# A change to a kernel

A Trainium2 kernel in Tile. Each change is traced through the code before it is run; then its result is given, and at the end why.

## The inputs

From the reference program:

~~~python
D_MODEL = 1024
BATCH = 1
SEQ = 512
DEPTH = 1
DEC_BATCH = 1
DEC_SEQ = 256
PAST_LEN = 128
RWKV_HEADS = 8
RWKV_HEAD_DIM = 64
RWKV_WIDTH = RWKV_HEADS * RWKV_HEAD_DIM
DECAY_LORA = 64
ICLR_LORA = 64
GATE_LORA = 128
RET_HEADS = 4
RET_HEAD_DIM = 128
RET_WIDTH = RET_HEADS * RET_HEAD_DIM
RET_CHUNK = 128
ROPE_BASE = 10000.0
D_FF = 2816
RWKV_COLS = 3 * RWKV_WIDTH + DECAY_LORA + ICLR_LORA + GATE_LORA
RET_COLS = 4 * RET_WIDTH
IN_COLS = RWKV_COLS + RET_COLS + 2 * D_MODEL
ALPHA = (2.0 * DEPTH) ** 0.25
BETA = (8.0 * DEPTH) ** -0.25
LN_EPS = 1e-5
RWKV_GN_EPS = 64e-5
RET_GN_EPS = 1e-6
F32 = jnp.float32
kernel_name = 'hybrid_rwkv7_retention_macaron_encoder'
_first_inputs = setup_inputs
_narrow_inputs = setup_inputs
~~~

The reference program's inputs, by name, type and shape:

~~~text
x_prompt: float32 [1, 512, 1024]
x_sample: float32 [1, 256, 1024]
ffn1_up: float32 [1, 1024, 5632]
ffn1_down: float32 [1, 2816, 1024]
ln1_g: float32 [1, 1024]
ln1_b: float32 [1, 1024]
w_in: float32 [1, 1024, 5888]
shift_prev: float32 [1, 1792]
shift_next: float32 [1, 1792]
rwkv_w0: float32 [1, 2, 512]
rwkv_w2: float32 [1, 2, 64, 512]
rwkv_a0: float32 [1, 2, 512]
rwkv_a2: float32 [1, 2, 64, 512]
rwkv_g2: float32 [1, 128, 512]
rwkv_k_k: float32 [1, 512]
rwkv_k_a: float32 [1, 512]
rwkv_r_k: float32 [1, 8, 64]
rwkv_lnx_g: float32 [1, 512]
rwkv_lnx_b: float32 [1, 512]
w_branch_a: float32 [1, 512, 1024]
w_branch_b: float32 [1, 512, 1024]
w_out: float32 [1, 1024, 1024]
ln2_g: float32 [1, 1024]
ln2_b: float32 [1, 1024]
ffn2_up: float32 [1, 1024, 5632]
ffn2_down: float32 [1, 2816, 1024]
ln3_g: float32 [1, 1024]
ln3_b: float32 [1, 1024]
~~~

## The kernel

This version passes the check below. Parts that the changes do not touch are left out, as marked.

~~~python
from contextlib import ExitStack
import numpy as np
import concourse.bass as bass
import concourse.tile as tile
from concourse import mybir
F32 = mybir.dt.float32
F32R = mybir.dt.float32r
BF16 = mybir.dt.bfloat16
AF = mybir.ActivationFunctionType
ALU = mybir.AluOpType
AX = mybir.AxisListType
PSUM = bass.MemoryType.PSUM
DRAM = bass.MemoryType.DRAM
P = 128
D = 1024
KT = D // P
TP, TS = 512, 256
T = TP + TS
SEGS = ((0, TP), (TP, T))
FF = 2816
NF = FF // P
W = 512
NFT = W // P
NH = 64
C = 64
NC = T // C
RH = 4
ALPHA = 2.0 ** 0.25
LN_EPS = 1e-5
# ... lines 30 to 35 stand in the diff
NV = 112
class Builder:
    def __init__(self, ctx, tc, I, O, dbg=None):
# ... lines 39 to 45 stand in the diff
    def nm(self, s):
        self.n += 1
        return f"{s}{self.n}"
    def psum(self, ctx, **bufs):
        self.pb = bufs
        self.ps = ctx.enter_context(self.tc.tile_pool(name=self.nm("ps"), bufs=1, space=PSUM))
    def pool(self, ctx, name, bufs):
        return ctx.enter_context(self.tc.tile_pool(name=self.nm(name), bufs=bufs))
    def b3(self, s, pool=None):
        return (pool or self.bp).tile([P, T], F32, tag="b3", name=self.nm(s))
    def mmps(self):
        return self.ps.tile([P, T], F32, tag="mm", name=self.nm("mm"), bufs=self.pb["mm"])
    def bank(self, tag="pc"):
        return self.ps.tile([P, 512], F32, tag=tag, name=self.nm(tag), bufs=self.pb[tag])
    def small(self, w, x):
        out = []
        for a, b in SEGS:
            ps = self.bank()[:, :b - a]
            self.nc.tensor.matmul(ps, w, x[:, a:b], start=True, stop=True)
            out.append((a, b, ps))
        return out
    def dump(self, key, ap, dst=None):
        if key in self.dbg:
            self.nc.sync.dma_start(self.dbg[key] if dst is None else dst(self.dbg[key]), ap)
    def load(self, name, shape, pool=None):
        t = (pool or self.const).tile(shape, F32, name=self.nm(name))
        self.nc.sync.dma_start(t, self.I[name])
        return t
    def consts(self):
# ... lines 75 to 77 left out
        for i, v in enumerate((4 * LN_EPS, LN_EPS, 64e-5, 1e-6)):
# ... lines 79 to 83 left out
        self.ident = self.load("ident", [P, P])
        self.bones = self.load("bones", [P, P])
        self.bmean = self.const.tile([P, P], F32, name="bmean")
        nc.scalar.mul(self.bmean, self.bones, 1.0 / NH)
        self.mask = self.load("mask", [P, 1, 2, C])
        self.flip = self.load("flip", [C, C])
        self.vm = self.const.tile([P, 14], F32, name="vm")
        nc.vector.tensor_tensor(out=self.vm, in0=vec[:, V_SP:V_SP + 14], in1=vec[:, V_SN:V_SN + 14], op=ALU.add)
        nc.vector.tensor_scalar(self.vm, self.vm, -1.0, 1.0, ALU.mult, ALU.add)
        self.ka1 = self.const.tile([P, 4], F32, name="ka1")
        nc.vector.tensor_scalar(self.ka1, vec[:, V_KA:V_KA + 4], -1.0, 1.0, ALU.mult, ALU.add)
# ... lines 95 to 98 left out
    def wtile(self, src, dims):
        nc = self.nc
        n = dims[0] * dims[1]
        raw = self.wp.tile([P, D], F32, tag="wr", name=self.nm("wr"))[:, :n]
        hi = self.wp.tile([P, D], F32R, tag="wh", name=self.nm("wh"))[:, :n]
        lo = self.wp.tile([P, D], F32R, tag="wl", name=self.nm("wl"))[:, :n]
        nc.sync.dma_start(raw.rearrange("p (a b) -> p a b", b=dims[1]), src)
        nc.scalar.copy(hi, raw)
        nc.vector.tensor_tensor(out=lo, in0=raw, in1=hi.bitcast(F32), op=ALU.subtract)
        return tuple(t.rearrange("p (a b) -> p a b", b=dims[1]) for t in (hi, lo))
    def split(self, src, hi, lo):
        self.nc.scalar.copy(hi, src)
        self.nc.vector.tensor_tensor(out=lo, in0=src, in1=hi.bitcast(F32), op=ALU.subtract)
    def mm3(self, ps, wt, xs, segs=SEGS):
        wh, wl = wt
        n = len(xs)
        for k, (xh, xl) in enumerate(xs):
            for i, (w, x) in enumerate(((wh, xh), (wh, xl), (wl, xh))):
                for a, b in segs:
                    o = ps[a, b] if isinstance(ps, dict) else ps[:, a:b]
                    self.nc.tensor.matmul(o, w[:, k], x[:, a:b], start=(k == 0 and i == 0),
                                          stop=(k == n - 1 and i == 2))
    def mmf(self, ps, w, x, segs=SEGS):
        for a, b in segs:
            self.nc.tensor.matmul(ps[:, a:b], w, x[:, a:b], start=True, stop=True)
    def proj(self, i):
        ps = self.mmps()
        self.mm3(ps, self.wtile(self.I["w_in"][i], (KT, P)), self.xs)
        return ps
    def xpair(self):
        h = self.xp.tile([P, T], F32R, tag="xh", name=self.nm("xh"))
        l = self.xp.tile([P, T], F32R, tag="xl", name=self.nm("xl"))
        return h, l
    def rsqrt(self, p, eps, o, t):
        nc = self.nc
        nc.scalar.activation(o, p, AF.Ln, bias=eps)
        nc.scalar.activation(o, o, AF.Exp, scale=-0.5)
        nc.vector.tensor_tensor(out=t, in0=o, in1=o, op=ALU.mult)
        nc.vector.scalar_tensor_tensor(out=t, in0=p, scalar=eps, in1=t, op0=ALU.add, op1=ALU.mult)
        nc.vector.scalar_tensor_tensor(out=o, in0=t, scalar=3.0, in1=o, op0=ALU.subtract, op1=ALU.mult)
    def layer_norm(self, pool, z, idx, eps_i, xs, seg, out=None):
        nc = self.nc
        g0 = V_LN[idx]
        a, b = seg
        n = b - a
        t2 = lambda s: pool.tile([P, TP], F32, tag="ln" + s, name=self.nm("ln"))[:, :n]
        acc, rs, tmp = t2("a"), t2("r"), t2("t")
        nc.vector.tensor_tensor(out=acc, in0=z[0][:, a:b], in1=z[1][:, a:b], op=ALU.add)
        for k in range(2, KT):
            nc.vector.tensor_tensor(out=acc, in0=acc, in1=z[k][:, a:b], op=ALU.add)
        mean = self.bank()[:, :n]
        nc.tensor.matmul(mean, self.ones, acc, start=True, stop=True)
        acc2 = t2("a")
        for k in range(KT):
            nc.vector.tensor_tensor(out=z[k][:, a:b], in0=z[k][:, a:b], in1=mean, op=ALU.subtract)
            dst = t2("s") if k else acc2
            nc.scalar.activation(dst, z[k][:, a:b], AF.Square)
            if k:
                nc.vector.tensor_tensor(out=acc2, in0=acc2, in1=dst, op=ALU.add)
        var = self.bank()[:, :n]
        nc.tensor.matmul(var, self.ones, acc2, start=True, stop=True)
        self.rsqrt(var, self.eps[:, eps_i:eps_i + 1], rs, tmp)
        for k in range(KT):
            zk = z[k][:, a:b]
            nc.vector.scalar_tensor_tensor(out=zk, in0=zk, scalar=-0.5, in1=rs, op0=ALU.mult, op1=ALU.mult)
            nc.scalar.activation(zk, zk, AF.Identity, bias=self.vcol(g0 + 8 + k), scale=self.vcol(g0 + k))
            if xs is not None:
                self.split(zk, xs[k][0][:, a:b], xs[k][1][:, a:b])
            if out is not None:
                nc.sync.dma_start(out[:, k, a:b], zk)
    def ffn(self, z, xs, up, down, after):
# ... lines 170 to 174 left out
        with ExitStack() as ctx:
            hp = self.pool(ctx, "hp", 9)
            hs = {}
            def do_up(j):
                pg = self.mmps()
# ... lines 180 to 182 left out
                pu = self.mmps()
                self.mm3(pu, self.wtile(up[j, :, 1], (KT, P)), xs)
                nc.vector.tensor_tensor(out=s, in0=s, in1=pu, op=ALU.mult)
                h = hp.tile([P, T], F32R, tag="hh", name=self.nm("hh"))
                l = hp.tile([P, T], F32R, tag="hl", name=self.nm("hl"))
                self.split(s, h, l)
                hs[j] = (h, l)
            def do_down(ci, segs=SEGS):
                ch = chunks[ci]
                a, b = segs[0][0], segs[-1][1]
                for n in range(KT):
                    ps = self.mmps()
                    self.mm3(ps, self.wtile(down[n, :, ch[0]:ch[-1] + 1], (len(ch), P)), [hs[j] for j in ch], segs)
                    if ci == 0:
                        nc.vector.scalar_tensor_tensor(out=z[n], in0=z[n], scalar=2.0 * ALPHA, in1=ps,
                                                       op0=ALU.mult, op1=ALU.add)
                    else:
                        nc.vector.tensor_tensor(out=z[n][:, a:b], in0=z[n][:, a:b], in1=ps[:, a:b], op=ALU.add)
            for ci, ch in enumerate(chunks):
                for q, j in enumerate(ch):
# ... lines 203 to 205 left out
            for seg in SEGS:
                do_down(len(chunks) - 1, (seg,))
                after(seg)
    def rope(self, ps, hi, lo):
        nc = self.nc
        sw, t = self.b3("sw", self.rb), self.b3("rt", self.rb)
        nc.scalar.copy(sw[0:NH], ps[NH:P])
        nc.scalar.copy(sw[NH:P], ps[0:NH])
        for a, b in SEGS:
            nc.vector.tensor_tensor(out=t[:, a:b], in0=ps[:, a:b], in1=self.cos[:, :b - a], op=ALU.mult)
            nc.vector.tensor_tensor(out=sw[:, a:b], in0=sw[:, a:b], in1=self.sin[:, :b - a], op=ALU.mult)
        nc.vector.tensor_tensor(out=t, in0=t, in1=sw, op=ALU.add)
        self.split(t, hi, lo)
    def ret_pools(self, ctx):
        rp = self.rp = self.pool(ctx, "rp", 1)
        self.rb = self.pool(ctx, "rb", 3)
        self.cos = self.load("cos", [P, TP], rp)
        self.sin = self.load("sin", [P, TP], rp)
    def ret_values(self, hp):
        nc, I, rp = self.nc, self.I, self.rp
# ... lines 226 to 229 left out
        for kh in range(2):
            i = 22 + 2 * hp
            src = I["w_in"][i:i + 2, :, 4 * kh:4 * kh + 4].rearrange("w p k c -> p w k c")
# ... lines 233 to 238 left out
            ws.append((wh, wl))
        for tt in range(6):
            if tt % 3 == 0:
                pv.append(self.mmps())
            dst = pv[tt // 3][:, (tt % 3) * 256:(tt % 3) * 256 + 256]
            ts = slice(tt * P, tt * P + P)
            for k in range(KT):
                xh, xl = self.xs[k]
                wh, wl = ws[k // 4]
                for q, (x, w) in enumerate(((xh, wh), (xh, wl), (xl, wh))):
                    nc.tensor.matmul(dst, x[:, ts], w[:, :, k % 4], start=(k == 0 and q == 0),
                                     stop=(k == KT - 1 and q == 2))
            if tt % 3 < 2:
                continue
            g = tt // 3
            v = self.b3("v", self.rb)
            nc.scalar.copy(v, pv[g])
            mu = rp.tile([P, 6, 1], F32, tag="mu", name=self.nm("mu"))
            v3 = v.rearrange("p (a e) -> p a e", e=P)
            nc.vector.tensor_reduce(out=mu, in_=v3, op=ALU.add, axis=AX.X)
            nc.vector.tensor_scalar(mu, mu, 1.0 / P, None, ALU.mult)
            nc.vector.tensor_tensor(out=v3, in0=v3, in1=mu.to_broadcast([P, 6, P]), op=ALU.subtract)
            sl = slice(3 * g, 3 * g + 3)
            self.split(v.rearrange("p (a e) -> p a e", e=256), vh[:, sl], vl[:, sl])
        self.rv = (vh, vl)
        yield
    def ret_seq(self, yd):
        nc, I, rp = self.nc, self.I, self.rp
        for h in range(RH):
            if h % 2 == 0:
                yield from self.ret_values(h // 2)
            hc = slice(h % 2 * P, h % 2 * P + P)
            vh, vl = (t[:, :, hc] for t in self.rv)
            qk = []
            for part in range(2):
                hi = rp.tile([P, T], F32R, tag=f"qh{part}", name=self.nm("qh"))
                lo = rp.tile([P, T], F32R, tag=f"ql{part}", name=self.nm("ql"))
                self.rope(self.proj(14 + 4 * part + h), hi, lo)
                qk.append((hi, lo))
                yield
            (qh, ql), (kh, kl) = qk
            G = rp.tile([P, RET_W], F32, tag="G", name=self.nm("G"))
            nc.sync.dma_start(G, I["ret"][h])
            sh = rp.tile([P, 5 * TP], F32R, tag="sh", name=self.nm("sh"))
            sl = rp.tile([P, 5 * TP], F32R, tag="sl", name=self.nm("sl"))
            at = lambda a, j, n: slice(4 * a + j * n, 4 * a + j * n + n)
            segs = lambda j: [(a, b) for a, b in SEGS if a + j * P < b]
            for j in range(TP // P):
                sp_ = self.mmps()
                for a, b in segs(j):
                    js = slice(a + j * P, a + j * P + P)
                    for q, (k, x) in enumerate(((kh, qh), (kh, ql), (kl, qh))):
                        nc.tensor.matmul(sp_[:, a:b], k[:, js], x[:, a:b], start=(q == 0), stop=(q == 2))
                s = self.b3("s", self.rb)
                g0 = RET_OFF - j * P
                for a, b in segs(j):
                    nc.vector.tensor_tensor(out=s[:, a:b], in0=sp_[:, a:b], in1=G[:, g0:g0 + b - a], op=ALU.mult)
# ... lines 296 to 302 stand in the diff
            for a, b in SEGS:
                nj = (b - a) // P
                for j in range(nj):
                    for q, (v, x) in enumerate(((vh, sh), (vh, sl), (vl, sh))):
                        nc.tensor.matmul(op[:, a:b], v[:, a // P + j], x[:, at(a, j, b - a)], start=(j == 0 and q == 0),
                                         stop=(j == nj - 1 and q == 2))
            rs, sq = self.b3("ors", self.rb), self.b3("osq", self.rb)
            nc.scalar.activation(sq, op, AF.Square)
            nc.vector.tensor_tensor(out=gs, in0=op, in1=gs, op=ALU.mult)
            for a, b, var in self.small(self.onesd, sq):
                self.rsqrt(var, self.eps[:, 3:4], rs[:, a:b], sq[:, a:b])
            nc.vector.scalar_tensor_tensor(out=rs, in0=gs, scalar=-0.5, in1=rs, op0=ALU.mult, op1=ALU.mult)
            nc.sync.dma_start(yd[h], rs)
            self.dump("yb", rs, lambda d: d[:, h])
            yield
    def shift(self, i, o):
        nc = self.nc
        ps = self.proj(i)
        nc.scalar.activation(o, ps, AF.Copy, scale=self.vm[:, i:i + 1])
        for a, b in SEGS:
            nc.vector.scalar_tensor_tensor(out=o[:, a + 1:b], in0=ps[:, a:b - 1], scalar=self.vcol(V_SP + i),
                                           in1=o[:, a + 1:b], op0=ALU.mult, op1=ALU.add)
            nc.vector.scalar_tensor_tensor(out=o[:, a:b - 1], in0=ps[:, a + 1:b], scalar=self.vcol(V_SN + i),
                                           in1=o[:, a:b - 1], op0=ALU.mult, op1=ALU.add)
        return o
    def prep(self, fill):
        nc = self.nc
        dt = lambda n, w: self.dram.tile([n, P, w], F32, name=self.nm("dd"))
        self.ard, self.kbd, self.vrd, self.ydd = dt(8, 2 * T), dt(8, 2 * T), dt(8, T), dt(8, T)
        self.bvd, self.ggd = dt(4, T), dt(4, T)
        self.pcs = self.const.tile([P, 2 * NFT, NC, 1], F32, name="pcs")
        pp = self.pp
        if True:
            lo = self.load("lora", [P, 2, W], pp)
            g2 = self.load("g2", [P, W], pp)
            self.reset = pp.tile([P, NC, C], BF16, name="reset")
            nc.vector.memset(self.reset, 1.0)
            nc.vector.memset(self.reset[:, :, 0:1], 0.0)
            lt = pp.tile([P, T], F32, name="lt")
            u = self.shift(12, self.t3("t"))
            nc.scalar.activation(lt[0:64], u[0:64], AF.Tanh)
            nc.scalar.copy(lt[64:P], u[64:P])
            sg = self.shift(13, self.t3("r"))
            nc.scalar.activation(sg, sg, AF.Sigmoid)
            for f in range(NFT):
                g = self.t3("e1")
                for a, b, ps in self.small(g2[:, f * P:f * P + P], sg):
                    nc.scalar.copy(g[:, a:b], ps)
                nc.sync.dma_start(self.ggd[f], g)
            for f in range(NFT):
                self.prep_f(f, lt, lo[:, :, f * P:f * P + P], fill)
# ... lines 354 to 360 stand in the diff
        ch = lambda t: t.rearrange("p (c t) -> p c t", t=C)
        k = self.shift(4 + f, self.t3("k"))
        fill()
        kk, t, m = self.t3("kk"), self.t3("t"), self.t3("m")
        nc.scalar.activation(kk, k, AF.Copy, scale=self.vcol(V_KK + f))
        nc.scalar.activation(t, kk, AF.Square)
        for a, b, ss in self.small(self.bones, t):
            nc.vector.tensor_scalar(m[:, a:b], ss, 1e-24, 65536.0, ALU.max, ALU.mult)
        nc.scalar.activation(t, m, AF.Ln)
        nc.scalar.activation(t, t, AF.Exp, scale=-0.5)
# ... lines 371 to 374 left out
        r = self.shift(f, self.t3("r"))
        fill()
        aa = []
        for d in range(2):
            u = 2 * f + d
            rev = (lambda t: t[:, ::-1]) if d else (lambda t: t)
            e2, e1 = self.t3("e2"), self.t3("e1")
            for p, q, zw in self.small(lo[0:64, d], lt[0:64]):
                nc.scalar.activation(e1[:, p:q], zw, AF.Sigmoid, bias=self.vcol(V_W0 + 4 * d + f))
            a = self.t3("a")
            for p, q, za in self.small(lo[64:P, d], lt[64:P]):
                nc.scalar.activation(a[:, p:q], za, AF.Sigmoid, bias=self.vcol(V_A0 + 4 * d + f))
            nc.vector.tensor_tensor_scan(e2, self.reset.rearrange("p c t -> p (c t)"), rev(e1), 0.0, ALU.mult, ALU.add)
            nc.scalar.activation(e1, e2, AF.Exp, scale=-KAPPA)
            nc.scalar.activation(e2, e2, AF.Exp, scale=KAPPA)
            aa.append(a)
            fill()
            ar = pp.tile([P, NC, 2, C], F32, tag="ar", name=self.nm("ar"))
            kb = pp.tile([P, NC, 2, C], F32, tag="kb", name=self.nm("kb"))
            e1c, e2c, kkc = ch(e1), ch(e2), ch(rev(kk))
            nc.scalar.copy(self.pcs[:, u], e1c[:, :, C - 1:C])
            nc.scalar.copy(ar[:, :, 1, 0:1], kkc[:, :, 0:1])
            nc.vector.tensor_tensor(out=ar[:, :, 1, 1:C], in0=kkc[:, :, 1:C], in1=e1c[:, :, 0:C - 1], op=ALU.mult)
            nc.vector.tensor_tensor(out=ar[:, :, 0], in0=ch(rev(r)), in1=e1c, op=ALU.mult)
            kt, bt, ac = kb[:, :, 0], kb[:, :, 1], ch(rev(a))
            nc.scalar.activation(kt, ac, AF.Identity, bias=self.ka1[:, f:f + 1], scale=self.vcol(V_KA + f))
            nc.vector.tensor_tensor(out=kt, in0=kt, in1=ch(rev(k)), op=ALU.mult)
            nc.vector.tensor_tensor(out=kt, in0=kt, in1=e2c, op=ALU.mult)
            nc.vector.tensor_tensor(out=bt, in0=ac, in1=kkc, op=ALU.mult)
            nc.vector.scalar_tensor_tensor(out=bt, in0=bt, scalar=-1.0, in1=e2c, op0=ALU.mult, op1=ALU.mult)
            nc.sync.dma_start(self.ard[u], ar.rearrange("p c a t -> p (c a t)"))
            nc.sync.dma_start(self.kbd[u], kb.rearrange("p c a t -> p (c a t)"))
            fill()
        v = self.shift(8 + f, self.t3("v"))
        fill()
        vc = self.t3("vc")
        for a, b, vmean in self.small(self.bmean, v):
# ... lines 412 to 418 stand in the diff
        nc.vector.tensor_tensor(out=q, in0=q, in1=aa[1], op=ALU.add)
        nc.scalar.activation(q, q, AF.Identity, bias=self.ka2[:, f:f + 1], scale=self.vcol(V_KA + f))
        nc.vector.tensor_tensor(out=q, in0=q, in1=k, op=ALU.mult)
        nc.vector.scalar_tensor_tensor(out=q, in0=q, scalar=self.vcol(V_RK + f), in1=r, op0=ALU.mult, op1=ALU.mult)
# ... lines 423 to 544 stand in the diff
            nc.vector.tensor_tensor(out=tv, in0=x[:, 0:t, t:t + 1].to_broadcast([96, t, n]),
# ... lines 546 to 602 stand in the diff
            h = pool.tile([P, T], F32R, tag="yh", name=self.nm("yh"))
            l = pool.tile([P, T], F32R, tag="yl", name=self.nm("yl"))
            self.split(raw, h, l)
            out.append((h, l))
        return out
    def load_b3(self, src):
        t = self.b3("ld")
        self.nc.sync.dma_start(t, src)
        return t
    def finish(self, f):
        nc = self.nc
        y, y1 = self.load_b3(self.ydd[2 * f]), self.load_b3(self.ydd[2 * f + 1])
        bv, g = self.load_b3(self.bvd[f]), self.load_b3(self.ggd[f])
        nc.vector.tensor_tensor(out=y, in0=y, in1=y1, op=ALU.add)
        sq, rs = y1, self.b3("yrs")
# ... lines 618 to 621 left out
        nc.scalar.activation(y, y, AF.Identity, bias=self.vcol(V_LB + f), scale=self.vcol(V_LG + f))
        nc.vector.tensor_tensor(out=y, in0=y, in1=bv, op=ALU.add)
        nc.vector.tensor_tensor(out=y, in0=y, in1=g, op=ALU.mult)
        self.dump("ya", y, lambda dd: dd[:, f])
        return y
    def merge(self, zp, yb, gd):
        nc, I = self.nc, self.I
        with ExitStack() as ctx0:
# ... lines 630 to 636 stand in the diff
                    if part:
                        ys = self.branch((self.finish(f) for f in range(NFT)), yp)
                    else:
                        ys = self.branch((self.load_b3(yb[h]) for h in range(RH)), yp)
                    for n in range(KT):
                        s = self.load_b3(gd[g0 + n])
                        ps = self.mmps()
                        self.mm3(ps, self.wtile(I[w][n], (4, P)), ys)
                        if part:
                            nc.vector.tensor_tensor(out=s, in0=s, in1=ps, op=ALU.mult)
                            nc.vector.tensor_tensor(out=m[n], in0=m[n], in1=s, op=ALU.add)
                            h = mp.tile([P, T], F32R, tag="mh", name=self.nm("mh"))
                            l = mp.tile([P, T], F32R, tag="ml", name=self.nm("ml"))
                            self.split(m[n], h, l)
                            ms.append((h, l))
                            self.dump("mix", m[n], lambda d: d[:, n])
                        else:
                            nc.vector.tensor_tensor(out=m[n], in0=s, in1=ps, op=ALU.mult)
# ... lines 655 to 690 stand in the diff
                self.dump("x2", z[k], lambda d: d[:, k])
            self.bp = self.pool(ctx, "b3", 3)
            lp = self.pool(ctx, "lp", 2)
            self.ffn(z, self.xs, I["f2u"], I["f2d"], lambda seg: self.layer_norm(lp, z, 3, 0, None, seg, O["y"]))
    def first(self, ctx):
        nc, I = self.nc, self.I
        zp = self.pool(ctx, "zp", 8)
        self.bp = self.pool(ctx, "b3", 3)
        lp = self.pool(ctx, "lp", 2)
        z = [self.b3("z", zp) for _ in range(KT)]
        xs = [self.xpair() for _ in range(KT)]
        for a, b in SEGS:
            for k in range(KT):
                nc.sync.dma_start(z[k][:, a:b], I["xT"][:, k, a:b])
                self.split(z[k][:, a:b], xs[k][0][:, a:b], xs[k][1][:, a:b])
        self.consts()
# ... lines 707 to 713 stand in the diff
def tokens_t(a, b):
    x = np.concatenate([a.reshape(TP, D), b.reshape(TS, D)], 0)
    return np.ascontiguousarray(x.T.reshape(KT, P, T).transpose(1, 0, 2))
def host_arrays(inputs):
    g = {k: np.asarray(v) for k, v in inputs.items()}
    A = {}
    A["xT"] = tokens_t(g["x_prompt"], g["x_sample"])
    for n, (u, d) in (("1", ("ffn1_up", "ffn1_down")), ("2", ("ffn2_up", "ffn2_down"))):
        A[f"f{n}u"] = g[u][0].reshape(KT, P, 2, NF, P).transpose(3, 1, 2, 0, 4)
        A[f"f{n}d"] = g[d][0].reshape(NF, P, KT, P).transpose(2, 1, 0, 3)
    w_in = g["w_in"][0]
    cols = np.arange(w_in.shape[1])
# ... lines 726 to 730 left out
    A["w_in"] = w_in[:, cols].reshape(KT, P, 46, P).transpose(2, 1, 0, 3)
    A["w_a"] = g["w_branch_a"][0].reshape(4, P, KT, P).transpose(2, 1, 0, 3)
    A["w_b"] = g["w_branch_b"][0].reshape(4, P, KT, P).transpose(2, 1, 0, 3)
    A["w_out"] = g["w_out"][0].reshape(KT, P, KT, P).transpose(2, 1, 0, 3)
# ... lines 735 to 737 left out
    A["vec"] = np.concatenate(rows, 0).T
# ... lines 739 to 741 left out
    A["ident"] = np.eye(P, dtype=f32)
    A["bones"] = np.kron(np.eye(2), np.ones((NH, NH))).astype(f32)
    s = np.arange(C)
    strict = (s[:, None] < s[None, :]).astype(f32)
    incl = (s[:, None] <= s[None, :]).astype(f32)
    A["mask"] = np.tile(np.concatenate([incl, strict], 1), (2, 1)).reshape(P, 1, 2, C)
    A["flip"] = np.ascontiguousarray(np.eye(C, dtype=f32)[::-1])
# ... lines 749 to 755 left out
    return {k: np.ascontiguousarray(v) for k, v in A.items()}
_OUTS = {"y": (P, KT, T)}
def kernel(**inputs):
# ... lines 759 to 763 left out
    I = {k: nc.dram_tensor(f"in_{k}", v.shape, mybir.dt.from_np(v.dtype), kind="ExternalInput").ap()
         for k, v in arrays.items()}
    O = {k: nc.dram_tensor(f"out_{k}", s, F32, kind="ExternalOutput").ap() for k, s in _OUTS.items()}
    with _tile.TileContext(nc) as tc, ExitStack() as ctx:
        Builder(ctx, tc, I, O).build()
    r = _run(nc, [{f"in_{k}": v for k, v in arrays.items()}], core_ids=[0])
    y = r.results[0]["out_y"].transpose(1, 0, 2).reshape(D, T).T
    return (np.ascontiguousarray(y[:TP]).reshape(1, TP, D), np.ascontiguousarray(y[TP:]).reshape(1, TS, D))
~~~

## The check

Each version is built for the chip and then run in the instruction-level simulator with its race detector on. The run must end, and the outputs must be finite and agree with the reference within bounds. A version can fail by a data race, a semaphore race, a deadlock, NaN or inf, wrong values, a read of memory that it has not written, or a refusal by the build. The simulator fills memory that was never written with NaN and refuses most reads of bytes that still belong to an earlier tile. Tile gives a tile its slot at its first write; tiles of one tag take their slots in the order in which the code first writes them, while other ready work may be reordered; a deadlock over slots is found when the kernel is built.

## Change 1, to the kernel above

~~~diff
--- before.py
+++ after.py
@@ -30,6 +30,8 @@
 KAPPA = float(np.exp(-0.5))
 RET_OFF = 384
 RET_W = RET_OFF + TP
+NG = 9
+EARLY = 0
 V_LN = {1: 0, 2: 16, 3: 32}
 V_SP, V_SN, V_W0, V_A0 = 48, 62, 76, 84
 V_KK, V_KA, V_RK, V_LG, V_LB = 92, 96, 100, 104, 108
@@ -39,7 +41,6 @@
         self.tc, self.nc, self.I, self.O, self.dbg = tc, tc.nc, I, O, dbg or {}
         self.const = ctx.enter_context(tc.tile_pool(name="const", bufs=1))
         self.wp = ctx.enter_context(tc.tile_pool(name="wp", bufs=2))
-        self.xp = ctx.enter_context(tc.tile_pool(name="xp", bufs=8))
         self.dram = ctx.enter_context(tc.tile_pool(name="dr", bufs=1, space=DRAM))
         self.bp = None
         self.n = 0
@@ -296,7 +297,7 @@
                 for a, b in segs(j):
                     sj = at(a, j, b - a)
                     self.split(s[:, a:b], sh[:, sj], sl[:, sj])
-                yield
+                yield True
             gs = self.b3("gs", self.rb)
             nc.scalar.activation(gs, self.proj(26 + h), AF.Silu)
             op = self.mmps()
@@ -354,7 +355,7 @@
             while fill():
                 pass
     def t3(self, tag):
-        bufs = {"k": 2, "r": 2, "e1": 2, "a": 3, "vc": 2}.get(tag, 1)
+        bufs = {"k": 2, "r": 2, "e1": 2, "a": 3}.get(tag, 1)
         return self.pp.tile([P, T], F32, tag=tag, name=self.nm(tag), bufs=bufs)
     def prep_f(self, f, lt, lo, fill):
         nc, pp = self.nc, self.pp
@@ -412,7 +413,7 @@
             nc.vector.tensor_tensor(out=vc[:, a:b], in0=v[:, a:b], in1=vmean, op=ALU.subtract)
         nc.sync.dma_start(self.vrd[2 * f], vc)
         fill()
-        vr = self.t3("vc")
+        vr = self.t3("m")
         nc.scalar.copy(vr, vc[:, ::-1])
         nc.sync.dma_start(self.vrd[2 * f + 1], vr)
         q = aa[0]
@@ -423,122 +424,105 @@
         for a, b, bon in self.small(self.bones, q):
             nc.vector.tensor_tensor(out=v[:, a:b], in0=v[:, a:b], in1=bon, op=ALU.mult)
         nc.sync.dma_start(self.bvd[f], v)
-    def gate(self, i, gd):
-        t = self.sp.tile([P, T], F32, tag="gt", name=self.nm("gt"))
-        wt = self.wtile(self.I["w_in"][30 + i], (KT, P))
-        ps = {(a, b): self.bank("m1")[:, :b - a] for a, b in SEGS}
-        self.mm3(ps, wt, self.xs)
-        for (a, b), p in ps.items():
-            self.nc.scalar.activation(t[:, a:b], p, AF.Sigmoid)
+    def gate(self, i, gd, pool, ps):
+        t = self.b3("gt", pool)
+        self.mm3(ps, self.wtile(self.I["w_in"][30 + i], (KT, P)), self.xs)
+        for a, b in SEGS:
+            self.nc.scalar.activation(t[:, a:b], ps[a, b], AF.Sigmoid)
         self.nc.sync.dma_start(gd[i], t)
-    def scan(self, gd):
-        nc = self.nc
+    def segbanks(self, tag):
+        return {(a, b): self.bank(tag)[:, :b - a] for a, b in SEGS}
+    def fillers(self, yb, gd, gates):
+        for score in self.ret_seq(yb):
+            yield
+            if score and gates:
+                t = self.mmps()
+                self.gate(gates.pop(0), gd, self.gp, {(a, b): t[:, a:b] for a, b in SEGS})
+                yield
+    def scan(self, gates, gd):
         with ExitStack() as ctx:
-            self.sp = sp = self.pool(ctx, "sp", 2)
-            self.sbd = {}
-            for d in range(2):
-                for q in range(2):
-                    t = sp.tile([P, P], F32, name=self.nm("sbd"), bufs=1)
-                    nc.gpsimd.memset(t, 0.0)
-                    self.sbd[d, q] = t
+            self.sp = self.pool(ctx, "sp", NG)
             for f in range(NFT):
                 self.pair(f)
-            for i in range(2 * KT):
-                self.gate(i, gd)
+            gp = self.pool(ctx, "gp", 1)
+            for i in gates:
+                self.gate(i, gd, gp, self.segbanks("m1"))
     def pair(self, f):
-        sp = self.sp
-        us = [self.load_unit(2 * f)]
-        self.scores(*us[0])
-        self.outer(*us[0])
-        us.append(self.load_unit(2 * f + 1))
-        self.scores(*us[1])
-        x = self.invert_load([t[3] for t in us])
-        self.outer(*us[1])
-        self.invert(x)
+        nc, sp = self.nc, self.sp
+        gs = []
+        d1 = self.dram.tile([2, 2, 24, 32, 32], F32, name=self.nm("d1"))
         for d in range(2):
-            self.join(d, us[d][3])
+            for g in range(3):
+                ar, kb, vr, sc, vu = self.load_group(2 * f + d, g)
+                self.scores(ar, kb, sc)
+                for i, blk in enumerate(self.diag(sc)):
+                    nc.sync.dma_start(d1[d, i, 8 * g:8 * g + 8].rearrange("b r c -> r b c"), blk)
+                self.outer(kb, vr, sc, vu)
+                gs.append((ar, sc, vu))
+        d2 = self.invert(d1)
+        for d in range(2):
+            for g in range(3):
+                sc = gs[3 * d + g][1]
+                for i, blk in enumerate(self.diag(sc)):
+                    nc.sync.dma_start(blk, d2[d, i, 8 * g:8 * g + 8].rearrange("b r c -> r b c"))
+                self.join(sc)
+        yt = [sp.tile([P, T], F32, tag="yt", name=self.nm("yt"), bufs=2) for _ in range(2)]
+        S = {}
         for i in range(8):
             for d in range(2):
-                ar, _, _, sc, vu = us[d]
                 for q in range(2):
                     c0, n = ((4, 8), (0, 4))[q] if d else ((0, 8), (8, 4))[q]
                     if i < n:
-                        self.step(d, q, i, c0 + i, i == n - 1, ar, sc, vu, self.pcs[:, 2 * f + d])
+                        c = c0 + i
+                        S[d, q] = self.step(d, q, c % 4, S.get((d, q)), i == n - 1, *gs[3 * d + c // 4],
+                                            self.pcs[:, 2 * f + d, c], yt[d], T - C - c * C if d else c * C)
         for d in range(2):
-            ar = us[d][0]
-            yt = sp.tile([P, T], F32, tag="yt", name=self.nm("yt"), bufs=1)
-            for a, b in SEGS:
-                py = self.bank(f"st{d}")[:, :b - a]
-                for c in range(a // C, b // C):
-                    cd = NC - 1 - c if d else c
-                    self.nc.tensor.transpose(py[:, c * C - a:c * C + C - a],
-                                             ar[0:64, cd].rearrange("p a t -> p (a t)"),
-                                             self.flip if d else self.ident[0:64, 0:64])
-                self.nc.scalar.copy(yt[:, a:b], py)
-            self.nc.sync.dma_start(self.ydd[2 * f + d], yt)
-    def load_unit(self, u):
+            nc.sync.dma_start(self.ydd[2 * f + d], yt[d])
+    def load_group(self, u, g):
         nc, sp = self.nc, self.sp
-        ar = sp.tile([P, NC, 2, C], F32, tag="ar", name=self.nm("ar"), bufs=3)
-        kb = sp.tile([P, NC, 2, C], F32, tag="kb", name=self.nm("kb"), bufs=1)
-        vr = sp.tile([P, T], F32, tag="vr", name=self.nm("vr"), bufs=1)
-        nc.sync.dma_start(kb.rearrange("p c a t -> p (c a t)"), self.kbd[u])
-        nc.sync.dma_start(ar.rearrange("p c a t -> p (c a t)"), self.ard[u])
-        nc.sync.dma_start(vr, self.vrd[u])
-        sc = sp.tile([P, NC, 2, 3, C], F32, tag="sc", name=self.nm("sc"), bufs=3)
-        vu = sp.tile([P, NC, 2, C], F32, tag="vu", name=self.nm("vu"), bufs=3)
-        return ar, kb, vr, sc, vu
-    def scores(self, ar, kb, vr, sc, vu):
+        tt = lambda tag, sh, **k: sp.tile([P] + sh, F32, tag=tag, name=self.nm(tag), **k)
+        ar, kb, vr = tt("ar", [4, 2, C]), tt("kb", [4, 2, C], bufs=3), tt("vr", [4 * C], bufs=3)
+        n = 8 * C
+        nc.sync.dma_start(kb.rearrange("p c a t -> p (c a t)"), self.kbd[u, :, n * g:n * g + n])
+        nc.sync.dma_start(ar.rearrange("p c a t -> p (c a t)"), self.ard[u, :, n * g:n * g + n])
+        nc.sync.dma_start(vr, self.vrd[u, :, n // 2 * g:n // 2 * (g + 1)])
+        return ar, kb, vr, tt("sc", [4, 2, 3, C]), tt("vu", [4, 2, C])
+    def scores(self, ar, kb, sc):
         nc = self.nc
         flat = lambda t: t.rearrange("p a t -> p (a t)")
-        for g in range(3):
-            cs = slice(4 * g, 4 * g + 4)
-            pb = [self.bank().rearrange("p (c a s) -> p c a s", a=2, s=C) for _ in range(2)]
-            for i in range(4):
-                c = 4 * g + i
-                for h in range(2):
-                    hs = slice(64 * h, 64 * h + 64)
-                    nc.tensor.matmul(flat(pb[h][:, i]), flat(kb[hs, c]), flat(ar[hs, c]), start=True, stop=True)
+        for h in range(2):
+            pb = self.bank().rearrange("p (c a s) -> p c a s", a=2, s=C)
+            hs = slice(64 * h, 64 * h + 64)
+            for c in range(4):
+                nc.tensor.matmul(flat(pb[:, c]), flat(kb[hs, c]), flat(ar[hs, c]), start=True, stop=True)
+            nc.vector.tensor_tensor(out=sc[:, :, h, 0:3:2], in0=pb, in1=self.mask.to_broadcast([P, 4, 2, C]),
+                                    op=ALU.mult)
+    def diag(self, sc):
+        return [sc[64 + 32 * i:96 + 32 * i, :, :, 2, 32 * i:32 * i + 32].rearrange("p c h t -> p (c h) t")
+                for i in range(2)]
+    def outer(self, kb, vr, sc, vu):
+        nc = self.nc
+        flat = lambda t: t.rearrange("p a t -> p (a t)")
+        pt = self.bank().rearrange("p (c h s) -> p c h s", h=2, s=C)
+        for c in range(4):
+            nc.tensor.transpose(flat(pt[:, c]), flat(kb[:, c]), self.ident)
+        nc.scalar.copy(sc[:, :, :, 1], pt)
+        pt = self.bank().rearrange("p (c s) -> p c s", s=P)
+        for i in range(2):
+            nc.tensor.transpose(pt[:, i], vr[:, P * i:P * i + P], self.ident)
+        for e in range(2):
+            nc.scalar.copy(vu[0:64, e::2].rearrange("p c h t -> p c (h t)"), pt[64 * e:64 * e + 64, 0:2])
+        pw = self.bank().rearrange("p (c h s) -> p c h s", h=2, s=C)
+        for c in range(4):
             for h in range(2):
-                nc.vector.tensor_tensor(out=sc[:, cs, h, 0:3:2], in0=pb[h], in1=self.mask.to_broadcast([P, 4, 2, C]),
-                                        op=ALU.mult)
-    def outer(self, ar, kb, vr, sc, vu):
-        nc = self.nc
-        flat = lambda t: t.rearrange("p a t -> p (a t)")
-        for g in range(3):
-            cs = slice(4 * g, 4 * g + 4)
-            pt = self.bank().rearrange("p (c h s) -> p c h s", h=2, s=C)
-            for i in range(4):
-                nc.tensor.transpose(flat(pt[:, i]), flat(kb[:, 4 * g + i]), self.ident)
-            nc.scalar.copy(sc[:, cs, :, 1], pt)
-            pt = self.bank().rearrange("p (c s) -> p c s", s=P)
-            for i in range(2):
-                c0 = (4 * g + 2 * i) * C
-                nc.tensor.transpose(pt[:, i], vr[:, c0:c0 + P], self.ident)
-            for e in range(2):
-                nc.scalar.copy(vu[0:64, 4 * g + e:4 * g + 4:2].rearrange("p c h t -> p c (h t)"),
-                               pt[64 * e:64 * e + 64, 0:2])
-            pw = self.bank().rearrange("p (c h s) -> p c h s", h=2, s=C)
-            for i in range(4):
-                c = 4 * g + i
-                for h in range(2):
-                    nc.tensor.matmul(pw[64:P, i, h], sc[0:64, c, h, 2], vu[0:64, c, h], start=True, stop=True)
-            nc.scalar.copy(vu[64:P, cs], pw[64:P])
-    def invert_load(self, scs):
+                nc.tensor.matmul(pw[64:P, c, h], sc[0:64, c, h, 2], vu[0:64, c, h], start=True, stop=True)
+        nc.scalar.copy(vu[64:P], pw[64:P])
+    def invert(self, d1):
         nc, sp = self.nc, self.sp
-        d1 = self.dram.tile([2, 2, 24, 32, 32], F32, name=self.nm("d1"))
-        x = sp.tile([96, 32, 32], F32, tag="x", name=self.nm("x"), bufs=1)
-        blk = [[sc[64 + 32 * i:96 + 32 * i, :, :, 2, 32 * i:32 * i + 32].rearrange("p c h t -> p (c h) t")
-                for i in range(2)] for sc in scs]
-        for u in range(2):
-            for i in range(2):
-                nc.sync.dma_start(d1[u, i].rearrange("b r c -> r b c"), blk[u][i])
+        d2 = self.dram.tile([2, 2, 24, 32, 32], F32, name=self.nm("d2"))
+        x, xt = (sp.tile([96, 32, 32], F32, tag=t, name=self.nm(t), bufs=1) for t in ("x", "xo"))
+        tm = sp.tile([96, 240], F32, tag="xt", name=self.nm("xt"), bufs=1)
         nc.sync.dma_start(x, d1.rearrange("u i b r c -> (u i b) r c"))
-        return x, blk
-    def invert(self, xb):
-        nc, sp = self.nc, self.sp
-        x, blk = xb
-        d2 = self.dram.tile([2, 2, 24, 32, 32], F32, name=self.nm("d2"))
-        tm = sp.tile([96, 240], F32, tag="xt", name=self.nm("xt"), bufs=1)
         for t in range(30, 0, -1):
             n = 31 - t
             tv = tm[:, :t * n].rearrange("p (a b) -> p a b", b=n)
@@ -546,57 +530,56 @@
                                     in1=x[:, t:t + 1, t + 1:].to_broadcast([96, t, n]), op=ALU.mult)
             nc.vector.tensor_tensor(out=x[:, 0:t, t + 1:], in0=x[:, 0:t, t + 1:], in1=tv, op=ALU.add)
         nc.vector.memset(x.rearrange("p a b -> p (a b)")[:, ::33], 1.0)
-        nc.sync.dma_start(d2.rearrange("u i b r c -> (u i b) r c"), x)
-        for u in range(2):
-            for i in range(2):
-                nc.sync.dma_start(blk[u][i], d2[u, i].rearrange("b r c -> r b c"))
-    def join(self, d, sc):
+        nc.scalar.copy(xt.rearrange("p a b -> p b a"), x)
+        nc.sync.dma_start(d2.rearrange("u i b r c -> (u i b) r c"), xt)
+        return d2
+    def join(self, sc):
         nc, sp = self.nc, self.sp
-        xt = sp.tile([P, 24, 32], F32, tag="xtr", name=self.nm("xtr"), bufs=1)
-        sc2 = sc.rearrange("p c h a t -> p (c h) a t")[:, :, 2]
-        nc.vector.transpose(out=xt[64:96], in_=sc2[64:96, :, 0:32])
-        for lo, hi in ((0, 16), (16, 24)):
-            pq = self.bank(f"st{d}").rearrange("p (b s) -> p b s", s=32)
-            for b in range(lo, hi):
-                nc.tensor.matmul(pq[96:P, b - lo], sc2[64:96, b, 32:64], xt[64:96, b], start=True, stop=True)
-            nc.vector.tensor_copy(xt[96:P, lo:hi], pq[96:P, :hi - lo])
-            pq = self.bank(f"st{d}").rearrange("p (b s) -> p b s", s=32)
-            for b in range(lo, hi):
-                nc.tensor.matmul(pq[64:96, b - lo], xt[96:P, b], sc2[96:P, b, 32:64], start=True, stop=True)
-            nc.vector.tensor_copy(sc2[64:96, lo:hi, 32:64], pq[64:96, :hi - lo])
-    def step(self, d, s, i, c, last, ar, sc, vu, pc):
+        a = sc.rearrange("p c h a t -> p (c h) a t")
+        inv, rk = a[:, :, 2], a[:, :, 0:2]
+        xr = sp.tile([P, 2, 8, 32], F32, tag="xr", name=self.nm("xr"), bufs=2)
+        x2, m1 = xr[96:P, 0], xr[96:P, 1]
+        nc.vector.transpose(out=x2, in_=inv[96:P, :, 32:64])
+        pq = self.bank("jn").rearrange("p (a b s) -> p a b s", b=8, s=32)[96:P]
+        for b in range(8):
+            nc.tensor.matmul(pq[:, 0, b], inv[64:96, b, 32:64], inv[64:96, b, 0:32], start=True, stop=True)
+        nc.vector.tensor_copy(m1, pq[:, 0])
+        nc.gpsimd.memset(inv[64:96, :, 32:64], 0.0)
+        for b in range(8):
+            nc.tensor.matmul(pq[:, 1, b], x2[:, b], m1[:, b], start=True, stop=True)
+        nc.vector.tensor_copy(inv[96:P, :, 0:32], pq[:, 1])
+        for e in range(2):
+            pg = self.bank("jn").rearrange("p (b a s) -> p b a s", a=2, s=C)[64:P]
+            for b in range(4):
+                nc.tensor.matmul(pg[:, b], inv[64:P, 4 * e + b], rk[64:P, 4 * e + b], start=True, stop=True)
+            nc.scalar.copy(rk[64:P, 4 * e:4 * e + 4], pg)
+    def step(self, d, q, c, S, last, ar, sc, vu, pc, yt, y0):
         nc, sp = self.nc, self.sp
-        flat = lambda t: t.rearrange("p a t -> p (a t)")
-        y = flat(ar[0:64, c])
-        S = self.sbd[d, s]
         st = self.bank(f"st{d}")
-        pw, pu, ps = st[:, 0:128], st[64:P, 128:256], st[:, 256:384]
-        w = vu[64:P, c]
-        if i:
-            nc.tensor.matmul(pw, flat(ar[:, c]), S, start=True, stop=True)
-            wt = sp.tile([P, 2, C], F32, tag=f"wt{d}{s}", name=self.nm("wt"), bufs=1)
-            nc.vector.tensor_tensor(out=flat(wt[64:P]), in0=pw[64:P], in1=flat(w), op=ALU.add)
-            nc.scalar.copy(y, pw[0:64])
-            w = wt[64:P]
-            sd = sp.tile([P, P], F32, tag=f"sd{d}{s}", name=self.nm("sd"), bufs=1)
-            nc.scalar.activation(sd, S, AF.Copy, scale=pc[:, c])
+        pw, ps = st[64:P, 0:128].rearrange("p (h t) -> p h t", h=2), st[:, 128:192]
+        hs = [slice(64 * h, 64 * h + 64) for h in range(2)]
+        if S is not None:
+            for h in range(2):
+                nc.tensor.matmul(pw[:, h], ar[hs[h], c, 1], S[hs[h]], start=True, stop=True)
+            nc.vector.tensor_tensor(out=vu[64:P, c], in0=pw, in1=vu[64:P, c], op=ALU.add)
+        new = None
+        if not last:
+            new = sp.tile([P, C], F32, tag=f"S{d}{q}", name=self.nm("S"), bufs=2)
+            for h in range(2):
+                nc.tensor.matmul(ps[hs[h]], sc[:, c, h, 1], vu[:, c, h], start=True, stop=True)
+            if S is None:
+                nc.vector.tensor_scalar(new, ps, pc, None, ALU.mult)
+            else:
+                sd = sp.tile([P, C], F32, tag=f"sd{d}{q}", name=self.nm("sd"), bufs=1)
+                nc.scalar.activation(sd, S, AF.Copy, scale=pc)
+                nc.vector.scalar_tensor_tensor(out=new, in0=ps, scalar=pc, in1=sd, op0=ALU.mult, op1=ALU.add)
+        py = self.bank("yy")[:, :C]
         for h in range(2):
-            nc.tensor.matmul(pu[:, 64 * h:64 * h + 64], sc[64:P, c, h, 2], w[:, h], start=True, stop=True)
-        nc.vector.tensor_copy(flat(vu[64:P, c]), pu)
-        for h in range(2):
-            nc.tensor.matmul(ps[:, 64 * h:64 * h + 64], flat(sc[:, c, h, 0:2]), vu[:, c, h], start=True, stop=True)
-        if not last:
-            for h in range(2):
-                hs = slice(64 * h, 64 * h + 64)
-                if i:
-                    nc.vector.scalar_tensor_tensor(out=S[hs, hs], in0=ps[64:P, hs], scalar=pc[hs, c],
-                                                   in1=sd[hs, hs], op0=ALU.mult, op1=ALU.add)
-                else:
-                    nc.vector.tensor_scalar(S[hs, hs], ps[64:P, hs], pc[hs, c], None, ALU.mult)
-        if i:
-            nc.vector.tensor_tensor(out=y, in0=ps[0:64], in1=y, op=ALU.add)
-        else:
-            nc.scalar.copy(y, ps[0:64])
+            if S is not None:
+                nc.tensor.matmul(py[hs[h]], S[hs[h]], ar[hs[h], c, 0], start=True, stop=False)
+            nc.tensor.matmul(py[hs[h]], vu[:, c, h], sc[:, c, h, 0], start=S is None, stop=True)
+        nc.scalar.copy(yt[:, y0:y0 + C], py[:, ::-1] if d else py)
+        return new
     def branch(self, raws, pool):
         out = []
         for raw in raws:
@@ -630,7 +613,7 @@
             mp = self.pool(ctx0, "mp", 8)
             ms = []
             with ExitStack() as ctx:
-                self.bp = self.pool(ctx, "b3", 11)
+                self.bp = self.pool(ctx, "b3", 8)
                 yp = self.pool(ctx, "yp", 4)
                 m = [self.b3("m", zp) for _ in range(KT)]
                 for part, (w, g0) in enumerate((("w_b", KT), ("w_a", 0))):
@@ -655,36 +638,42 @@
             lp = self.pool(ctx0, "lp", 2)
             z = [self.b3("z", zp) for _ in range(KT)]
             for n in range(KT):
-                h, l = self.xs[n]
-                nc.scalar.mul(z[n], h.bitcast(F32), ALPHA)
-                nc.vector.scalar_tensor_tensor(out=z[n], in0=l.bitcast(F32), scalar=ALPHA, in1=z[n], op0=ALU.mult, op1=ALU.add)
+                nc.sync.dma_start(z[n], self.x1d[:, n])
             self.xs = [self.xpair() for _ in range(KT)]
             for seg in SEGS:
                 a, b = seg
                 for n in range(KT):
                     ps = self.mmps()
                     self.mm3(ps, self.wtile(I["w_out"][n], (KT, P)), ms, (seg,))
-                    nc.vector.tensor_tensor(out=z[n][:, a:b], in0=z[n][:, a:b], in1=ps[:, a:b], op=ALU.add)
+                    nc.vector.scalar_tensor_tensor(out=z[n][:, a:b], in0=z[n][:, a:b], scalar=ALPHA, in1=ps[:, a:b],
+                                                   op0=ALU.mult, op1=ALU.add)
                 self.layer_norm(lp, z, 2, 1, self.xs, seg)
         return z
     def build(self, stages=9):
         nc, I, O = self.nc, self.I, self.O
         yb = self.dram.tile([4, P, T], F32, name="ybd")
         gd = self.dram.tile([2 * KT, P, T], F32, name="gd")
+        self.x1d = self.dram.tile([P, KT, T], F32, name="x1d")
+        with ExitStack() as cx:
+            self.xp = self.pool(cx, "xp", 8)
+            with ExitStack() as ctx:
+                self.psum(ctx, mm=3, pc=2)
+                self.first(ctx)
+            gates = list(range(2 * KT))
+            with ExitStack() as ctx:
+                self.psum(ctx, mm=3, pc=2)
+                self.pp = self.pool(ctx, "pp", 1)
+                self.gp = self.pool(ctx, "gp", 1)
+                self.ret_pools(ctx)
+                early = [gates.pop(0) for _ in range(EARLY)]
+                seq = self.fillers(yb, gd, early)
+                self.prep(lambda: next(seq, 0) is None)
+            with ExitStack() as ctx:
+                self.psum(ctx, m1=2, pc=2, jn=1, st0=1, st1=1, yy=1)
+                self.scan(gates, gd)
         with ExitStack() as ctx:
             self.psum(ctx, mm=3, pc=2)
-            self.first(ctx)
-        with ExitStack() as ctx:
-            self.psum(ctx, mm=3, pc=2)
-            self.pp = self.pool(ctx, "pp", 1)
-            self.ret_pools(ctx)
-            seq = self.ret_seq(yb)
-            self.prep(lambda: next(seq, 0) is None)
-        with ExitStack() as ctx:
-            self.psum(ctx, m1=2, pc=2, st0=2, st1=2)
-            self.scan(gd)
-        with ExitStack() as ctx:
-            self.psum(ctx, mm=3, pc=2)
+            self.xp = self.pool(ctx, "xp", 8)
             zp = self.pool(ctx, "zp", 8)
             z = self.merge(zp, yb, gd)
             for k in range(KT):
@@ -707,7 +696,7 @@
         def after(seg):
             if seg[0] == 0:
                 self.xs = [self.xpair() for _ in range(KT)]
-            self.layer_norm(lp, z, 1, 0, self.xs, seg)
+            self.layer_norm(lp, z, 1, 0, self.xs, seg, self.x1d)
         self.ffn(z, xs, I["f1u"], I["f1d"], after)
         for k in range(KT):
             self.dump("x1", z[k], lambda d: d[:, k])
~~~

### Trace

1. Hunks in order.
- Constants: `NG = 9`, `EARLY = 0`.
- `xp` leaves `__init__`; `build` opens it twice.
- `ret_seq`: `yield True` after each score block.
- `t3`: tag `vc` drops to 1 slot; `vr` moves to tag `m`.
- `gate`, `segbanks`, `fillers`: gate takes its pool and PSUM dict.
- `scan`: `sp` with 9 slots, `sbd` memsets removed, pool `gp`.
- `pair`, `load_group`: six groups of 4 chunks; `ar`, `sc`, `vu` 9 slots, `kb`, `vr` 3, `yt` 2.
- `scores`, `diag`, `outer`: per group, `pc` banks.
- `invert`: new `xo`, transposed store to `d2`.
- `join`: `xr`, `jn` bank, folds the inverse into `rk`.
- `step`: state `[P, C]`, banks `st{d}` and `yy`, matmuls from partitions 0 and 64.
- `merge`: `b3` 11 to 8, `z` read from `x1d`.
- `build`: `x1d`, new PSUM tags.
- `first`: `layer_norm` stores to `x1d`.

2. Fillers. With `early = []`, `score and gates` is false, so `fillers` yields None once per yield of `ret_seq`. `next(seq, 0) is None` stays true until exhaustion, as before. All 16 gates run in `scan`, inside `cx`, where `self.xs` is alive.

3. Tag `m`. `vr` takes the single slot of `m`. The printed writer of `m` precedes it, and lines 371 to 374, its readers, are left out but stand earlier in the code. `vr` reads `vc`, which is alone on its tag. The next `m` waits only for the store of `vr`, which depends on nothing later.

4. PSUM in `scan`: m1 2 + pc 2 + jn 1 + st0 1 + st1 1 + yy 1 = 8 banks, exactly the 8 per partition.

5. SBUF in `scan`, KiB per partition: `ar` 9×2 = 18, `kb` 3×2 = 6, `vr` 3×1 = 3, `sc` 9×6 = 54, `vu` 9×2 = 18, `x` 4, `xo` 4, `xt` 0.94, `yt` 6, `xr` 2×2 = 4, `S` 8×0.25 = 2, `sd` 1, `gp` 3. The sum is about 124. With `xp` 48 and `wp` 24 it is 196. The printed constants add about 2.7, and left-out blocks add more. The old scan pool summed to about 118, so growth is near 6 against roughly 208 usable; the printed lines show no overflow.

6. Slots in `pair`. Six groups live until the steps end, in 9 slots. For f=1, groups 0 to 2 take free slots and group 3 waits for a release from f=0, which needs nothing of f=1. `kb` and `vr` are released after `outer`. For `S{d}{q}` with 2 slots, trip i reads the old tile and writes the new, and trip i+1 reuses the slot freed by the `yy` matmul of trip i. No cycle forms.

7. Indices. d=0: q=0 gives c 0..7, q=1 gives c 8..11. d=1: q=0 gives c 4..11, q=1 gives c 0..3. `gs[3*d + c//4]` with `c % 4` picks the chunk. For d=1, c=0 gives y0 = 768−64 = 704 and c=11 gives 0, so `yt` is fully written. `d1[d, i, 8g:8g+8]` covers 24 blocks over g = 0..2 before `x` is loaded.

8. First reads. `scores` writes slots 0 and 2 of `sc` on 128 partitions and `outer` writes slot 1. `vu[0:64]` and `vu[64:P]` are written in `outer`. `pq[:, 0]` and `pq[:, 1]` are written before their copies. `S` is None at i=0 and is never read after `last`. `x1d[:, k, a:b]` is stored for both segments before `merge` loads it, and `z*ALPHA + ps` equals the old sum.

9. Algebra of `join`. With stored X = [[X1, X1·M·X2],[0, X2]], the diagonal blocks now hold X1ᵀ and X2ᵀ. `m1` = Mᵀ·X1ᵀ; with `x2` = X2 as stationary, `pq[:, 1]` = X2ᵀ·Mᵀ·X1ᵀ, the lower-left block of Xᵀ. The upper-right block is zeroed after the matmuls that read M. `pg` = X·`rk`, so `step` gets `rk`ᵀ·Xᵀ·w, the same value as before. `x2` and `m1` both start at partition 96.

10. Row tiles in `join`. The first eight matmuls read partitions 64:96 and the second eight read 96:128, both into `pq`. The second set reads `m1`, written by `nc.vector.tensor_copy(m1, pq[:, 0])`, which waits for all of the first set. That copy separates them.

11. Row tiles in `step`, bank `st`. The Trainium skill, "PSUM — Partial Sum Buffer", states that different row tiles may not access one bank at the same time, that software must synchronise them, and that two such writes into one bank × quadrant raised the collision error when measured. The "TensorE: Matmul & The Clock Gate" page of the Trainium skill states that the row tile follows the operands' start partition and that matmuls in distinct row groups run concurrently. Is there such a pair here? First trip with state, i=1, d=0, q=0, c=1:
- h=0: `matmul(pw[:, 0], ar[0:64, 1, 1], S[0:64])`, row tile at 0, output partitions 64:128, columns 0:64 of `st0`.
- h=1: `matmul(pw[:, 1], ar[64:128, 1, 1], S[64:128])`, row tile at 64, output partitions 64:128, columns 64:128 of the same bank.
Both write quadrants 2 and 3 of one bank, 64 fp32 columns each.

12. Does anything stand between them? They are neighbours in the `for h` loop. Both read `S`, written whole by one instruction, and the long-loaded `ar`, so both are ready together. The second reads nothing of the first, and Tile gives two TensorE instructions queue order only. Program order of start and end does not prevent overlap. The old code had one matmul with the block-diagonal `sbd` over 128 partitions, and its scores used one bank per h. The pair recurs on every trip with i ≥ 1: 20 per `pair`, 80 in all. The suspicion does not close.

13. Remaining matmuls. `ps[hs[h]]` contracts all 128 partitions for both h, into different quadrants. In `yy`, h=0 writes partitions 0:64 and h=1 writes 64:128; each group starts with `start=True` on its own quadrants, so the written bits stay apart. A 64-row matmul followed by a 128-row one shares array rows with it. The Trainium skill does not say how mixed tilings into one bank behave, so this stays a lesser doubt. `scores` keeps one bank per h.

14. `merge` with 8 `b3` slots. The printed `finish` holds y, y1, bv, g and rs, five tiles; lines 618 to 621 are left out. Each `y` is released after `split`. The printed lines show no shortage.

15. Weighing. Space, slots, first reads and the algebra close on printed lines, with SBUF margin and `b3` depth resting partly on unseen lines. The certain fault is step 11: two row tiles write the same bank and quadrants of `st{d}` with no wait, first at f=0, i=1. The forecast is a PSUM bank conflict, classed as a data race; a build refusal of the same pair is the second possibility.

Verdict before the run: it fails with a data race (chance of passing: 17 in 100).

### Result

The version failed with a data race.

~~~text
PsumBankConflict: PSUM bank conflict (core 0): PE WRITE(st0942_7666) and the earlier PE WRITE(st0942_7666) both use PSUM bank 3, partitions 64-95, and nothing orders them: the earlier instruction is PE instruction #5492 and engine PE is only synchronized with PE instructions through #5488. PSUM collision: two Tensor Engine matmuls from different row tiles (stationary operands at SBUF partitions 0 and 64, tiling mode 64x64) write the same PSUM bank quadrant (partitions 64-127 and 64-127) without ordering. The PE array runs different row tiles of one tiling mode concurrently; on trn2 this is NRT error 1004 (PSUM_COLLISION) at 4 or more fp32 columns per matmul and silently wrong sums at 1-2 columns.
Prior Instruction I-7667 :  PE Matmult wait:S[DVE_49]>=699 out=[dt.float32@st0942_7666_set+32768:[[512, 64], [1, 64]]] in=[dt.float32@S931_7631_set:[[64, 64], [1, 64]], dt.float32@ar840_7086_set+192:[[512, 64], [1, 64]]] start_tensor_calc=True stop_tensor_calc=True tile_size=(64, 64) tile_position=(0, 64) 
Current Instruction I-7668 :  PE Matmult out=[dt.float32@st0942_7666_set+32832:[[512, 64], [1, 64]]] in=[dt.float32@S931_7631_set+4096:[[64, 64], [1, 64]], dt.float32@ar840_7086_set+32960:[[512, 64], [1, 64]]] start_tensor_calc=True stop_tensor_calc=True tile_size=(64, 64) tile_position=(64, 64)  update:S[PE_49]+=3
~~~

## Trying a fix

Steps 11 and 12 found this: I-7667 and I-7668 are the h=0 and h=1 writes of `pw` in `step`, row tiles 0 and 64, 64 columns each, both into partitions 64-127 of `st0942_7666`. The repair sends each h to its own quadrants, since no bank is free.

~~~diff
--- before.py
+++ after.py
@@ -557,10 +557,11 @@
         nc, sp = self.nc, self.sp
         st = self.bank(f"st{d}")
-        pw, ps = st[64:P, 0:128].rearrange("p (h t) -> p h t", h=2), st[:, 128:192]
+        pw, ps = st[:, 0:64], st[:, 128:192]
         hs = [slice(64 * h, 64 * h + 64) for h in range(2)]
         if S is not None:
             for h in range(2):
-                nc.tensor.matmul(pw[:, h], ar[hs[h], c, 1], S[hs[h]], start=True, stop=True)
-            nc.vector.tensor_tensor(out=vu[64:P, c], in0=pw, in1=vu[64:P, c], op=ALU.add)
+                nc.tensor.matmul(pw[hs[h]], ar[hs[h], c, 1], S[hs[h]], start=True, stop=True)
+            for h in range(2):
+                nc.vector.tensor_tensor(out=vu[64:P, c, h], in0=pw[hs[h]], in1=vu[64:P, c, h], op=ALU.add)
         new = None
         if not last:
~~~

The h=0 product now lands in partitions 0-63 and h=1 in 64-127, so the two row tiles share no quadrant; the later `ps` writes wait for the adds through `vu`. PSUM stays at 8 banks. Each add has one SBUF input, and its PSUM input may start elsewhere, as in the old `step`. The doubt is `py`, whose 64-row and 128-row matmuls accumulate in one quadrant and were not yet reached with a state; the values behind it are also untested. Chance of passing: 77 in 100.

The patched version passed the check.

The pass confirms that the reported conflict is gone and that the mixed tilings of `py` get through; the patched version was not run on a chip. The patch cures the fault by moving the h=0 product to other quadrants, adds no wait between the two matmuls, and keeps the change whole. It gives up the single add for both heads, now two. The run shows no other place that needs mending.

## Why change 1 failed

The deciding rule is in the message and in the Trainium skill, "PSUM — Partial Sum Buffer": unordered writes from different row tiles of one tiling mode may not meet in one bank quadrant, and disjoint columns do not help. The earlier kernel was protected by one 128-row matmul on the block-diagonal `sbd`. The page also quotes the vendor's wider wording, no shared bank at the same time. The patch keeps both row tiles in one bank, in different quadrants, so it satisfies the quadrant rule that the check applies but not that wider wording. On a chip, the failing version's 64 fp32 columns mean error 1004.

The trace in hindsight. Steps 11 and 12 decided it. The count 7+3+7+3 = 20 per `pair`, 80 in all, holds. Step 5 has a false number: the old scan pool sums to about 122 KiB, not 118 (`ar` 18, `kb` 6, `vr` 3, `sc` 54, `vu` 18, `gt` 6, `x` 4, `yt` 3, `xtr` 3, `sbd` 2, `wt` 2, `sd` 2, `xt` 0.94), so the growth is near 2, not 6; its conclusion stands. The doubts on SBUF space, PSUM banks and slots (steps 4 to 6, 14) are settled, since the patched version built and ran. It keeps the mixed tilings in `yy` from step 13, so the check accepts them. Its pass also supports the algebra of step 9. Step 3 is inexact in placing the readers of `m` in the left-out lines 371 to 374: one reader is printed, `nc.scalar.activation(t, m, AF.Ln)`, and it too stands before `vr`, so the conclusion stands. Steps 3, 5 and 14 rested partly on left-out lines.

To carry over. When a change issues matmuls of one tiling mode from different row tiles, as when it splits one 128-row matmul into per-head matmuls whose operands start at partitions 0 and 64, list the bank and output quadrants of each. If two from different row tiles share a bank quadrant and nothing but queue order stands between them, disjoint columns do not prevent the collision.
